# Order of the seven partial products in the opening block of each Strassen-style FFN group, and the matching semaphore table

A Trainium2 kernel in raw Bass, reviewed for correctness before it was run.

## The reference

~~~python
import jax, jax.numpy as jnp
from jax import lax
import numpy as np
D_MODEL = 1024
BATCH = 1
SEQ = 512
DEPTH = 2
DEC_BATCH = 8
DEC_SEQ = 1
PAST_LEN = 4096
PAGE_SIZE = 128
R_HEADS = 4
R_DK = 128
R_DV = 128
G_HEADS = 4
G_EXP = 128
G_DV = 128
M_INNER = 2 * D_MODEL
M_HEADS = 4
M_DH = M_INNER // M_HEADS
M_CONV = 4
QKV_BLOCK = 4
D_FF = 2816
CHUNK = 64
EPS = 1e-6
ROPE_BASE = 10000.0
N_EVEN = (DEPTH + 1) // 2
N_ODD = DEPTH // 2
EVEN_IN = 2 * R_HEADS * (R_DK + R_DV) + 2 * G_HEADS * (G_EXP + G_DV)
EVEN_OUT = R_HEADS * R_DV + G_HEADS * G_DV
kernel_name = 'hybrid_retention_hgrn2_mlstm_macaron_step'
def rmsnorm(x, g):
    xf = x.astype(jnp.float32)
    y = xf * lax.rsqrt(jnp.mean(xf * xf, axis=-1, keepdims=True) + EPS)
    return (y * g.astype(jnp.float32)).astype(x.dtype)
def head_norm(x, g, center):
    if center:
        x = x - jnp.mean(x, axis=-1, keepdims=True)
    return x * lax.rsqrt(jnp.mean(x * x, axis=-1, keepdims=True) + EPS) * g.astype(jnp.float32)
def swiglu(x, wg, wu, wd):
    return (jax.nn.silu(x @ wg) * (x @ wu)) @ wd
def rotary(x, pos):
    half = x.shape[-1] // 2
    inv = ROPE_BASE ** (-jnp.arange(half, dtype=jnp.float32) / half)
    ang = pos.astype(jnp.float32)[:, None] * inv[None, :]
    cos = jnp.cos(ang)[None, :, None, :]
    sin = jnp.sin(ang)[None, :, None, :]
    x1, x2 = x[..., :half], x[..., half:]
    return jnp.concatenate([x1 * cos - x2 * sin, x1 * sin + x2 * cos], axis=-1)
def chunk_len(T):
    return CHUNK if T % CHUNK == 0 else T
def to_chunks(x, L):
    B, T = x.shape[:2]
    return jnp.moveaxis(x.reshape((B, T // L, L) + x.shape[2:]), 1, 0)
def from_chunks(y):
    y = jnp.moveaxis(y, 0, 1)
    return y.reshape((y.shape[0], y.shape[1] * y.shape[2]) + y.shape[3:])
def retention_scan(q, k, v, S0, log_gamma):
    T = q.shape[1]
    L = chunk_len(T)
    idx = jnp.arange(L, dtype=jnp.float32)
    dec_in = jnp.exp(log_gamma[None, :] * (idx + 1.0)[:, None])
    dec_out = jnp.exp(log_gamma[None, :] * (L - 1.0 - idx)[:, None])
    diff = idx[:, None] - idx[None, :]
    dmat = jnp.where(diff[None] >= 0, jnp.exp(log_gamma[:, None, None] * jnp.maximum(diff, 0.0)[None]), 0.0)
    g_l = jnp.exp(log_gamma * L)
    def step(S, inp):
        qc, kc, vc = inp
        inter = jnp.einsum('blhk,bhkv->blhv', qc, S) * dec_in[None, :, :, None]
        scores = jnp.einsum('bthk,bshk->bhts', qc, kc) * dmat[None]
        intra = jnp.einsum('bhts,bshv->bthv', scores, vc)
        S_new = g_l[None, :, None, None] * S + jnp.einsum('bshk,bshv->bhkv', kc * dec_out[None, :, :, None], vc)
        return S_new, inter + intra
    S, ys = lax.scan(step, S0, (to_chunks(q, L), to_chunks(k, L), to_chunks(v, L)))
    return from_chunks(ys), S
def hgrn2_scan(q, k, logf, v, S0):
    T = q.shape[1]
    L = chunk_len(T)
    mask = jnp.tril(jnp.ones((L, L), dtype=bool))
    def step(S, inp):
        qc, kc, gc, vc = inp
        bcum = jnp.cumsum(gc, axis=1)
        inter = jnp.einsum('blhe,bhev->blhv', qc * jnp.exp(bcum), S)
        rel = bcum[:, :, None] - bcum[:, None, :]
        rel = jnp.where(mask[None, :, :, None, None], rel, -jnp.inf)
        scores = jnp.einsum('btshe,bshe->bhts', qc[:, :, None] * jnp.exp(rel), kc)
        intra = jnp.einsum('bhts,bshv->bthv', scores, vc)
        btot = bcum[:, -1]
        S_new = jnp.exp(btot)[..., None] * S + jnp.einsum('bshe,bshv->bhev', kc * jnp.exp(btot[:, None] - bcum), vc)
        return S_new, inter + intra
    S, ys = lax.scan(step, S0, (to_chunks(q, L), to_chunks(k, L), to_chunks(logf, L), to_chunks(v, L)))
    return from_chunks(ys), S
def mlstm_scan(q, k, v, ig, lf, C0, n0, m0):
    T = q.shape[1]
    L = chunk_len(T)
    mask = jnp.tril(jnp.ones((L, L), dtype=bool))
    def step(carry, inp):
        C, n, m = carry
        qc, kc, vc, ic, fc = inp
        b = jnp.cumsum(fc, axis=1)
        inter_log = b + m[:, None, :]
        dlog = b[:, :, None, :] - b[:, None, :, :] + ic[:, None, :, :]
        dlog = jnp.where(mask[None, :, :, None], dlog, -jnp.inf)
        m_row = jnp.maximum(inter_log, jnp.max(dlog, axis=2))
        w_inter = jnp.exp(inter_log - m_row)
        qk = jnp.einsum('bthk,bshk->btsh', qc, kc) * jnp.exp(dlog - m_row[:, :, None, :])
        num = w_inter[..., None] * jnp.einsum('bthk,bhkv->bthv', qc, C) + jnp.einsum('btsh,bshv->bthv', qk, vc)
        den = w_inter * jnp.einsum('bthk,bhk->bth', qc, n) + jnp.sum(qk, axis=2)
        den = jnp.maximum(jnp.abs(den), jnp.exp(-m_row))
        h = num / den[..., None]
        b_end = b[:, -1]
        s_log = b_end[:, None] - b + ic
        m_new = jnp.maximum(b_end + m, jnp.max(s_log, axis=1))
        a = jnp.exp(b_end + m - m_new)
        ws = jnp.exp(s_log - m_new[:, None])
        C_new = a[..., None, None] * C + jnp.einsum('bshk,bshv->bhkv', kc * ws[..., None], vc)
        n_new = a[..., None] * n + jnp.einsum('bshk,bsh->bhk', kc, ws)
        return (C_new, n_new, m_new), h
    (C, n, m), hs = lax.scan(step, (C0, n0, m0), (to_chunks(q, L), to_chunks(k, L), to_chunks(v, L), to_chunks(ig, L), to_chunks(lf, L)))
    return from_chunks(hs), C, n, m
def causal_conv(x, buf, w, b):
    T = x.shape[1]
    xp = jnp.concatenate([buf, x], axis=1)
    y = b + w[0] * xp[:, 0:T]
    for j in range(1, M_CONV):
        y = y + w[j] * xp[:, j:j + T]
    return y, xp[:, -(M_CONV - 1):]
def headwise(x, w):
    B, T, _ = x.shape
    xb = x.reshape(B, T, w.shape[0], w.shape[1])
    return jnp.einsum('btni,nio->btno', xb, w).reshape(B, T, -1)
def even_mixer(h, pos, S_ret0, S_hg0, w_in, w_out, ret_g, hg_g, lb):
    f32 = jnp.float32
    B, T, _ = h.shape
    widths = [R_HEADS * R_DK, R_HEADS * R_DK, R_HEADS * R_DV, R_HEADS * R_DV,
              G_HEADS * G_EXP, G_HEADS * G_EXP, G_HEADS * G_DV, G_HEADS * G_DV]
    splits = [int(s) for s in np.cumsum(widths)[:-1]]
    rq, rk, rv, rg, gq, gf, gi, gg = jnp.split(h @ w_in, splits, axis=-1)
    log_gamma = jnp.log(1.0 - 2.0 ** (-5.0 - jnp.arange(R_HEADS, dtype=f32)))
    q = rotary(rq.astype(f32).reshape(B, T, R_HEADS, R_DK), pos)
    k = rotary(rk.astype(f32).reshape(B, T, R_HEADS, R_DK), pos) * (R_DK ** -0.5)
    v = rv.astype(f32).reshape(B, T, R_HEADS, R_DV)
    o_r, S_ret = retention_scan(q, k, v, S_ret0.astype(f32), log_gamma)
    o_r = head_norm(o_r, ret_g, False).reshape(B, T, -1) * jax.nn.silu(rg.astype(f32))
    lbh = lb.reshape(G_HEADS, G_EXP)
    gf_ = gf.astype(f32).reshape(B, T, G_HEADS, G_EXP)
    logf = jnp.log(lbh + (1.0 - lbh) * jax.nn.sigmoid(gf_))
    kk = (1.0 - lbh) * jax.nn.sigmoid(-gf_)
    qq = jax.nn.silu(gq.astype(f32)).reshape(B, T, G_HEADS, G_EXP)
    vv = gi.astype(f32).reshape(B, T, G_HEADS, G_DV)
    o_g, S_hg = hgrn2_scan(qq, kk, logf, vv, S_hg0.astype(f32))
    o_g = head_norm(o_g, hg_g, False).reshape(B, T, -1) * jax.nn.sigmoid(gg.astype(f32))
    y = jnp.concatenate([o_r, o_g], axis=-1).astype(h.dtype) @ w_out
    return y, S_ret, S_hg
def odd_mixer(h, C0, n0, m0, conv0, w_in, conv_w, conv_b, wq, wk, wv, w_ig, b_ig, w_fg, b_fg, norm_g, skip, w_down):
    f32 = jnp.float32
    B, T, _ = h.shape
    xm, z = jnp.split(h @ w_in, 2, axis=-1)
    xc, conv_new = causal_conv(xm, conv0.astype(xm.dtype), conv_w, conv_b)
    xc = jax.nn.silu(xc)
    q = headwise(xc, wq)
    k = headwise(xc, wk)
    v = headwise(xm, wv)
    gate_in = jnp.concatenate([q, k, v], axis=-1)
    ig = (gate_in @ w_ig + b_ig).astype(f32)
    lf = jax.nn.log_sigmoid((gate_in @ w_fg + b_fg).astype(f32))
    rs = lambda a: a.astype(f32).reshape(B, T, M_HEADS, M_DH)
    hc, C, n, m = mlstm_scan(rs(q), rs(k) * (M_DH ** -0.5), rs(v), ig, lf, C0.astype(f32), n0.astype(f32), m0.astype(f32))
    hc = head_norm(hc, norm_g, True).reshape(B, T, M_INNER) + skip.astype(f32) * xc.astype(f32)
    y = (hc * jax.nn.silu(z.astype(f32))).astype(h.dtype) @ w_down
    return y, C, n, m, conv_new
def trunk(x, pos, s_ret, s_hg, s_C, s_n, s_m, s_conv, prm):
    lb_all = jnp.cumsum(jax.nn.softmax(prm['hg_lb_logits'].astype(jnp.float32), axis=0), axis=0)
    o_ret, o_hg, o_C, o_n, o_m, o_conv = [], [], [], [], [], []
    for layer in range(DEPTH):
        ng = prm['norm_g'][layer]
        x = x + 0.5 * swiglu(rmsnorm(x, ng[0]), prm['ffn_w_gate'][layer, 0], prm['ffn_w_up'][layer, 0], prm['ffn_w_down'][layer, 0])
        hn = rmsnorm(x, ng[1])
        if layer % 2 == 0:
            e = layer // 2
            y, sr, sh = even_mixer(hn, pos, s_ret[:, e], s_hg[:, e], prm['ev_w_in'][e], prm['ev_w_out'][e],
                                   prm['ret_norm_g'][e], prm['hg_norm_g'][e], lb_all[layer])
            o_ret.append(sr)
            o_hg.append(sh)
        else:
            o = layer // 2
            y, c, n, m, cv = odd_mixer(hn, s_C[:, o], s_n[:, o], s_m[:, o], s_conv[:, o],
                                       prm['ml_w_in'][o], prm['ml_conv_w'][o], prm['ml_conv_b'][o],
                                       prm['ml_w_q'][o], prm['ml_w_k'][o], prm['ml_w_v'][o],
                                       prm['ml_w_ig'][o], prm['ml_b_ig'][o], prm['ml_w_fg'][o], prm['ml_b_fg'][o],
                                       prm['ml_norm_g'][o], prm['ml_skip'][o], prm['ml_w_down'][o])
            o_C.append(c)
            o_n.append(n)
            o_m.append(m)
            o_conv.append(cv)
        x = x + y
        x = x + 0.5 * swiglu(rmsnorm(x, ng[2]), prm['ffn_w_gate'][layer, 1], prm['ffn_w_up'][layer, 1], prm['ffn_w_down'][layer, 1])
    y = rmsnorm(x, prm['final_norm_g'])
    st = lambda lst: jnp.stack(lst, axis=1).astype(x.dtype)
    return y, st(o_ret), st(o_hg), st(o_C), st(o_n), st(o_m), st(o_conv)
def setup_inputs(seed: int = 0) -> dict:
    key = jax.random.key(seed)
    ks = iter(list(jax.random.split(key, 40)))
    f32 = jnp.float32
    nrm = lambda shape, s: jax.random.normal(next(ks), shape, f32) * s
    gain = lambda shape: 1.0 + nrm(shape, 0.02)
    return {
        'x_prompt': nrm((BATCH, SEQ, D_MODEL), 1.0),
        'x_sample': nrm((DEC_BATCH, DEC_SEQ, D_MODEL), 1.0),
        'state_ret': nrm((DEC_BATCH, N_EVEN, R_HEADS, R_DK, R_DV), 0.1),
        'state_hgrn': nrm((DEC_BATCH, N_EVEN, G_HEADS, G_EXP, G_DV), 0.5),
        'state_mlstm_C': nrm((DEC_BATCH, N_ODD, M_HEADS, M_DH, M_DH), 0.05),
        'state_mlstm_n': nrm((DEC_BATCH, N_ODD, M_HEADS, M_DH), 0.05),
        'state_mlstm_m': nrm((DEC_BATCH, N_ODD, M_HEADS), 1.0),
        'state_mlstm_conv': nrm((DEC_BATCH, N_ODD, M_CONV - 1, M_INNER), 1.0),
        'norm_g': gain((DEPTH, 3, D_MODEL)),
        'final_norm_g': gain((D_MODEL,)),
        'ffn_w_gate': nrm((DEPTH, 2, D_MODEL, D_FF), D_MODEL ** -0.5),
        'ffn_w_up': nrm((DEPTH, 2, D_MODEL, D_FF), D_MODEL ** -0.5),
        'ffn_w_down': nrm((DEPTH, 2, D_FF, D_MODEL), D_FF ** -0.5),
        'ev_w_in': nrm((N_EVEN, D_MODEL, EVEN_IN), D_MODEL ** -0.5),
        'ev_w_out': nrm((N_EVEN, EVEN_OUT, D_MODEL), EVEN_OUT ** -0.5),
        'ret_norm_g': gain((N_EVEN, R_HEADS, R_DV)),
        'hg_norm_g': gain((N_EVEN, G_HEADS, G_DV)),
        'hg_lb_logits': nrm((DEPTH + 1, G_HEADS * G_EXP), 0.5),
        'ml_w_in': nrm((N_ODD, D_MODEL, 2 * M_INNER), D_MODEL ** -0.5),
        'ml_conv_w': nrm((N_ODD, M_CONV, M_INNER), 0.5),
        'ml_conv_b': nrm((N_ODD, M_INNER), 0.01),
        'ml_w_q': nrm((N_ODD, M_INNER // QKV_BLOCK, QKV_BLOCK, QKV_BLOCK), QKV_BLOCK ** -0.5),
        'ml_w_k': nrm((N_ODD, M_INNER // QKV_BLOCK, QKV_BLOCK, QKV_BLOCK), QKV_BLOCK ** -0.5),
        'ml_w_v': nrm((N_ODD, M_INNER // QKV_BLOCK, QKV_BLOCK, QKV_BLOCK), QKV_BLOCK ** -0.5),
        'ml_w_ig': nrm((N_ODD, 3 * M_INNER, M_HEADS), 0.3 * (3 * M_INNER) ** -0.5),
        'ml_b_ig': nrm((N_ODD, M_HEADS), 0.1),
        'ml_w_fg': nrm((N_ODD, 3 * M_INNER, M_HEADS), 0.3 * (3 * M_INNER) ** -0.5),
        'ml_b_fg': jnp.linspace(3.0, 6.0, M_HEADS, dtype=f32)[None, :] + nrm((N_ODD, M_HEADS), 0.01),
        'ml_norm_g': gain((N_ODD, M_HEADS, M_DH)),
        'ml_skip': gain((N_ODD, M_INNER)),
        'ml_w_down': nrm((N_ODD, M_INNER, D_MODEL), M_INNER ** -0.5),
    }
def reference(x_prompt, x_sample, state_ret, state_hgrn, state_mlstm_C, state_mlstm_n, state_mlstm_m, state_mlstm_conv,
              norm_g, final_norm_g, ffn_w_gate, ffn_w_up, ffn_w_down, ev_w_in, ev_w_out, ret_norm_g, hg_norm_g,
              hg_lb_logits, ml_w_in, ml_conv_w, ml_conv_b, ml_w_q, ml_w_k, ml_w_v, ml_w_ig, ml_b_ig, ml_w_fg,
              ml_b_fg, ml_norm_g, ml_skip, ml_w_down):
    prm = {'norm_g': norm_g, 'final_norm_g': final_norm_g, 'ffn_w_gate': ffn_w_gate, 'ffn_w_up': ffn_w_up,
           'ffn_w_down': ffn_w_down, 'ev_w_in': ev_w_in, 'ev_w_out': ev_w_out, 'ret_norm_g': ret_norm_g,
           'hg_norm_g': hg_norm_g, 'hg_lb_logits': hg_lb_logits, 'ml_w_in': ml_w_in, 'ml_conv_w': ml_conv_w,
           'ml_conv_b': ml_conv_b, 'ml_w_q': ml_w_q, 'ml_w_k': ml_w_k, 'ml_w_v': ml_w_v, 'ml_w_ig': ml_w_ig,
           'ml_b_ig': ml_b_ig, 'ml_w_fg': ml_w_fg, 'ml_b_fg': ml_b_fg, 'ml_norm_g': ml_norm_g,
           'ml_skip': ml_skip, 'ml_w_down': ml_w_down}
    f32 = jnp.float32
    bp, tp = x_prompt.shape[0], x_prompt.shape[1]
    z_ret = jnp.zeros((bp, N_EVEN, R_HEADS, R_DK, R_DV), f32)
    z_hg = jnp.zeros((bp, N_EVEN, G_HEADS, G_EXP, G_DV), f32)
    z_C = jnp.zeros((bp, N_ODD, M_HEADS, M_DH, M_DH), f32)
    z_n = jnp.zeros((bp, N_ODD, M_HEADS, M_DH), f32)
    z_m = jnp.zeros((bp, N_ODD, M_HEADS), f32)
    z_conv = jnp.zeros((bp, N_ODD, M_CONV - 1, M_INNER), x_prompt.dtype)
    pos_p = jnp.arange(tp, dtype=jnp.int32)
    y_prompt, ret_p, hg_p, C_p, n_p, m_p, conv_p = trunk(x_prompt, pos_p, z_ret, z_hg, z_C, z_n, z_m, z_conv, prm)
    pos_s = PAST_LEN + jnp.arange(x_sample.shape[1], dtype=jnp.int32)
    y_sample, ret_s, hg_s, C_s, n_s, m_s, conv_s = trunk(x_sample, pos_s, state_ret, state_hgrn, state_mlstm_C,
                                                         state_mlstm_n, state_mlstm_m, state_mlstm_conv, prm)
    return (y_prompt, y_sample, ret_p, hg_p, C_p, n_p, m_p, conv_p, ret_s, hg_s, C_s, n_s, m_s, conv_s)
_drawn_inputs = setup_inputs
def setup_inputs(seed=0):
    import zlib
    import numpy as np
    out = dict(_drawn_inputs(seed))
    spreads = {}
    factors = {'final_norm_g': 2.85,
     'ret_norm_g': 5.697,
     'hg_norm_g': 5.492,
     'ml_norm_g': 6.492,
     'ml_skip': 8.0}
    for name, (base, spread) in spreads.items():
        noise = np.random.default_rng([zlib.crc32(name.encode()), seed]).standard_normal(out[name].shape)
        drawn = base * np.exp(spread * noise) if base else spread * noise
        out[name] = __import__('jax').numpy.asarray(drawn.astype(out[name].dtype))
    for name, factor in factors.items():
        out[name] = (out[name] * factor).astype(out[name].dtype)
    return out
~~~

## The kernel before

This version passed the check below.

Parts that the change does not touch are left out, as marked.

~~~python
import math
from contextlib import ExitStack
import numpy as np
import concourse.bass as bass
from concourse import mybir
F32 = mybir.dt.float32
F32R = mybir.dt.float32r
U32 = mybir.dt.uint32
ALU = mybir.AluOpType
ACT = mybir.ActivationFunctionType
AX = mybir.AxisListType
P = 128
DM = 1024
KD = DM // P
TP = 512
NS = 8
T = TP + NS
HT = T // 2
NC = TP // P
FF = 2816
KF = FF // P
KU = KF // 2
NH = 4
MI = 2048
KM = MI // P
DH = MI // NH
PAST = 4096
EPS = 1e-6
BIG = 1e30
FB = KF // 2
STG = (0, 2)
NPS = (3, 1)
LEVELS = [64, 32, 16, 8, 4, 2, 1]
V_NORM, V_FIN, V_RET, V_HG, V_LB = 0, 48, 56, 60, 64
V1_ROWS = 76
V_CW, V_CB, V_MG, V_SK = 0, 64, 80, 96
V2_ROWS = 112
C_ID, C_CAUS, C_BD, C_SEL, C_EYE = 0, 128, 256, 288, 800
C_PERS = C_EYE + NS * NS
E_COS, E_SIN = 0, T
E_D = 2 * T
E_KDEC = E_D + NH * TP
E_MASK = E_KDEC + NC * NH
E_RESET = E_MASK + (len(LEVELS) + 1) * P
E_COLS = E_RESET + TP
def shape_tables():
# ... lines 47 to 75 left out
    ev[:, E_RESET:E_RESET + TP] = (np.arange(TP) % P != 0)[None]
    return pers, ev
def hybrid_trunk(nc, a, o):
    ctx = ExitStack()
    with ctx:
        sems = {}
        CARRY = {"o_qk": ("g_s", 32), "o_qke": ("g_cp", 32), "o_tok": ("g_le", 28), "o_tke": ("g_ee", 28), "o_e": ("g_lv", 28),
# ... lines 83 to 93 left out
        def S(name):
            name = CARRY[name][0] if name in CARRY else name
            if name not in sems:
                sems[name] = ctx.enter_context(nc.semaphore("s_" + name))
            return sems[name]
        def reach(name, n):
            return S(name), n + (CARRY[name][1] if name in CARRY else 0)
        def ld_count(u, j, elsewhere):
            return 8 * (u - elsewhere - j % 2) + 16
        base = (nc.sbuf_base + 63) // 64 * 64
        avail = nc.sbuf_usable_end - base
        cur = [0]
        def place(name, shape, dt=F32, at=None):
# ... lines 107 to 110 left out
            assert offset + size <= avail, (name, offset + size, avail)
            return nc.alloc_sbuf_tensor_at("m_" + name, list(shape), dt, offset=base + offset)
        x = place("x", [P, KD, T])
        pers = place("pers", [P, C_PERS])
# ... lines 115 to 136 left out
        NT = KD // 2
# ... lines 138 to 196 left out
        def halves(ap, n):
            return ap.rearrange("p (n a b) -> p n a b", a=2, b=LEVELS[n])
        EV = [(5, h) for h in range(NH)] + [(4, h) for h in range(NH)] + [(6, h) for h in range(NH)]
        EV += [(g, h) for h in range(NH) for g in (1, 0, 2)] + [(3, h) for h in range(NH)] + [(7, h) for h in range(NH)]
        HB = 10
        QS, QK, SS = 264, 328, 392
        OUT_E = (2, 1, 3, 0, 2, 1, 0, 3)
        cur[0] = h_at
        xm = place("xm", [P, KM, T])
        xc = place("xc", [P, KM, T])
        zz = place("zz", [P, KM, T])
        cbuf_at = cur[0]
        cbuf = place("cbuf", [P, KM, NS * 3])
        w4 = place("w4", [P, 3, KM, 4])
        gw = place("gw", [P, 2, KM, NS])
        tail = cur[0]
        c_stage = place("c_stage", [NS * 3, MI], at=tail)
        gwr = place("gwr", [P, 2, 3, KM, 4, 4], at=h_end)
        gwp = place("gwp", [P, KM, 4, 4], at=h_end + 6144)
        assert h_end + 6144 + 1024 <= h_at + 3 * KM * T * 4
        y_hi = place("y_hi", [P, KM, T], F32R, at=h_at)
        y_lo = place("y_lo", [P, KM, T], F32R, at=h_at + KM * T * 4)
        v8 = place("v8", [NS, 2, DH], at=cur[0])
        rows = place("rows", [P, 2, DH])
        n_tok = rows[32:32 + NS * NH, 0, :]
        neg_m = rows[96:96 + NH, 1, :]
        exp_m = rows[64:64 + NH, 1, :]
        h8 = place("h8", [P, DH])
        gc = place("gc", [P, NC, NH])
        wcol = place("wcol", [P, NC, NH])
        nmt = place("nmt", [P, NH])
        m4 = place("m4", [NH, 6, NS])
        b4 = place("b4", [NH, 4])
        ab = place("ab", [P, NH, 3, NS], at=211008)
        wks = place("wks", [P, NH, 4, NS], at=211392)
        nt = place("nt", [P, 4, NS * NH], at=211904)
        npo = place("npo", [P, NH * 4])
        vsum = place("vsum", [P, NC])
        s8 = place("s8", [P, 8])
        dg = place("dg", [NS, P], at=cbuf_at + 2304)
        assert base + cur[0] <= base + 211008
        npt = place("npt", [NH * 4, P], at=cbuf_at + 768)
        cur[0] = n_at
        mq = place("mq", [P, 4, T])
        mk = place("mk", [P, 4, T])
        k_tok = place("k_tok", [P, NC, DH])
        m_vtok = place("m_vtok", [P, NC, DH])
        assert cur[0] <= n_end
        cur[0] = h_at + 2 * KM * T * 4
        OS = 4
        o_raw = place("o_raw", [P, OS, 4 * P])
        o_hi = place("o_hi", [P, OS, 4 * P], F32R)
        o_lo = place("o_lo", [P, OS, 4 * P], F32R)
        assert cur[0] <= h_at + (2 * KM + 4 * (NH - 1)) * T * 4
        cur[0] = w_at
        CR = 5
        bd = place("bd", [P, 3, 4, P])
        conv_o = place("conv_o", [11, MI], at=cur[0])
        c_ring = place("c_ring", [P, CR, DH])
        md4 = place("md4", [P, NC, P])
        m_p = place("m_p", [P, 1280])
        st_c = place("st_c", [P, 2, DH])
        qcs = place("qcs", [P, 3, DH])
        assert cur[0] <= w_end
        qc = [qcs[:, 0, :], qcs[:, 1, :], qcs[:, 2, :], acc[:, 0:DH]]
        UR = 8
        u_ring = place("u_ring", [P, UR, DH], at=h_end)
        vb = [place("vb0", [P, DH], at=h_end + UR * DH * 4)[:, :], pers[:, C_SEL:C_SEL + DH]]
        g_parts, gsel = tmp[0][:, :], tmp[3][:, 0:2 * NH]
        gi4, lf4, gx4 = tmp[1][0:NH, :], tmp[2][0:NH, :], tmp[3][0:NH, :]
        negm_b, m_e = tmp[2][:, 0:TP], tmp[3][:, 0:TP]
        mqs = place("mqs", [P, 2, 4, NS], at=cbuf_at)
        pnk = place("pnk", [P, 4, 2 * NS], at=cbuf_at + 256)
        yst = place("yst", [P, 4, NS], at=cbuf_at + 512)
        yss = place("yss", [P, 4, NS], at=cbuf_at + 640)
        rd = place("rd", [P, NS], at=cbuf_at + 1280)
        aq = place("aq", [P, NS], at=cbuf_at + 1312)
        qkr = place("qkr", [P, NS], at=cbuf_at + 1344)
        v_scr = nc.dram_tensor("v_scr", (NH, NS, DH), F32).ap()
        e_scr = nc.dram_tensor("e_scr", (2, NS, NH * P), F32).ap()
        ps = ctx.enter_context(nc.psum_tensor("ps", [P, 8, 512], F32))
        y_bank = lambda c: (4, 6, 2, 0, 4)[c]
        y_scale = lbv[:, 0:2, :].rearrange("p a b -> p (a b)")
        def x_slot(d):
            return ps[:, 4 + 2 * (d % 2):6 + 2 * (d % 2), :].rearrange("p a t -> p (a t)")
        def pair(i):
            return ps[:, 2 * i:2 * i + 2, 0:HT]
        def two(ap):
            return ap.rearrange("p (a b) -> p a b", a=2)
        by_rstd, by_rstd_e = two(rstd[:, :]), w_raw[:, :, KD * P:KD * P + HT]
        ident = pers[:, C_ID:C_ID + P]
        NORM_OF = (0, 2, 3, 5)
        slot_e = lambda u: 2 if u == 2 else u % 2
        def evicted(u):
            own = [w for w in range(u + 1) if (EV[w][0] < 2) == (EV[u][0] < 2)]
            return S("e_ev" if EV[u][0] < 2 else "e_dv"), len(own)
        def shaped(u):
            return S("e_af"), len([w for w in range(u + 1) if EV[w][0] in (4, 5, 7)])
        def tile_cols(w, c):
            return w.rearrange("(k p) n -> p k n", p=P)[:, :, bass.ds(c * P, P)]
        first_unit, n_units = {}, 0
        for name, n in (("up0", 2 * NPS[0]), ("dn0", 16), ("in_e", 32), ("out_e", 8), ("up1", 2 * KF + 16),
                        ("up2", 2 * NPS[1]), ("dn2", 16), ("in_o", 32), ("out_o", 32), ("up3", 2 * KF), ("dn3", 16)):
            first_unit[name] = n_units
            n_units += n
        BLOCKS = [(q, c, i, f) for q in range(2) for c in range(2) for i, f in enumerate(range(c * FB if c else NPS[q], (c + 1) * FB))]
        FIRST = [[[w[0:2] for w in BLOCKS].index((q, c)) for c in range(2)] for q in range(2)]
        LAST = [[FIRST[q][c] + FB - (0 if c else NPS[q]) - 1 for c in range(2)] for q in range(2)]
        F0 = [KF * n for n in STG]
        DN = [first_unit[f"dn{n}"] for n in STG]
        PLAIN_END = [first_unit[f"up{n}"] + 2 * p for n, p in zip(STG, NPS)]
        X_R = (0, 4 * KD)
        NORM_S = [NORM_OF[n] for n in STG]
        A_LOT, B_LOT, C_LOT = 1, 2, 3
        X_, Y_, Z_, V_ = range(4)
        def lot(b, k):
            return 3 * b + k
        def product(b, k):
            q, c, i, f = BLOCKS[b]
            before = 7 * FIRST[q][c]
            if k in ("P7", "P3", "P4"):
                late = ("P7", "P1", "P3", "P4") if b < LAST[q][c] else ("P7", "P3", "P4")
                return before + 4 + 7 * i + late.index(k) + 1
            if i == 0:
                return before + ("P1", "P5", "P6", "P2").index(k) + 1
            return before + 4 + 7 * (i - 1) + ("P7", "P1", "P3", "P4", "P6", "P2", "P5").index(k) + 1
        def first_lot_products(b):
            return max(product(b, "P5"), product(b, "P6"))
        raw_set = lambda b: (BLOCKS[b][3] + 1 - BLOCKS[b][1]) % 2
        a_slot = lambda b: (BLOCKS[b][3] + 1) % 2
        part = lambda b: acc[:, b % 2 * HT:b % 2 * HT + HT]
        raw_loaded = lambda b: (S(f"f_ld{raw_set(b)}"), 32 * raw_set(b) + 64 * len([w for w in range(b + 1) if raw_set(w) == raw_set(b)]))
        raw_before = lambda b: [w for w in range(b) if raw_set(w) == raw_set(b)][-1]
        sbank = lambda b, k: ps[:, 4 * (BLOCKS[b][3] % 2) + k, 0:HT]
        W_ELSEWHERE = 2
        dn_pair = lambda c, d: ((2 + d) % 4, d % 2)[c]
        OUT_O = [(0, 0), (0, 1), (0, 2), (1, 0), (1, 1), (1, 2), (2, 0), (2, 1), (2, 2), (0, 3), (1, 3), (2, 3)]
        OUT_O += [(d, q) for d in range(3, KD) for q in range(4)]
        NU = NH * NS * 4
        done_by = {first_unit["out_o"] + 15: 0}
        for u in range(first_unit["out_o"] + 16, n_units + 1):
            if u < first_unit["up3"]:
                more = u % 2
            else:
                more = 2
            done_by[u] = min(NU, done_by[u - 1] + more)
        blocks_before = lambda u: done_by[u] if u in done_by else 0
        blocks_of = lambda u: range(blocks_before(u - 1), blocks_before(u))
        assert done_by[n_units - 1] == NU
        def c_block(n):
            h, b, k = n // (4 * NS), n // 4 % NS, n % 4
            return b, 0, h, slice(k * P, (k + 1) * P)
        def multiplied(n):
            return reach("c_qk", 3 * (n // 4) + n % 4) if n % 4 else reach("c_fa", n // 4 + 1)
        def even_blocks(u):
            c, i = divmod(u - first_unit["up1"], 2 * FB + KD)
            i = i + 2 * FB * c
            return (i // 2 - 1,) if i % 2 == 0 and 2 <= i < 2 + 4 * NS else ()
        slot_base = lambda i: 128 if i < 4 else 64
        kept_base = lambda i: 64 if i < 4 else 0
        X_STAGE = {"dn0": 1, "out_e": 2, "dn1": 3, "dn2": 4, "out_o": 5, "dn3": 6}
        GAIN = [V_NORM + KD * i for i in range(6)] + [V_FIN]
        block = ctx.enter_context(nc.Block())
        @block.sync
        def _(sp):
            rows = [(V_NORM, a["norm_g"].rearrange("l n (k p) -> (l n k) p", p=P), 0),
                    (V_FIN, a["final_norm_g"].rearrange("(k p) -> k p", p=P), 0),
                    (V_RET, a["ret_norm_g"].rearrange("a h p -> (a h) p"), 0),
                    (V_HG, a["hg_norm_g"].rearrange("a h p -> (a h) p"), 0),
                    (V_LB, a["hg_lb_logits"].rearrange("a (h p) -> (a h) p", p=P), 0),
                    (V_CW, a["ml_conv_w"].rearrange("a j (k p) -> (a j k) p", p=P), 1),
                    (V_CB, a["ml_conv_b"].rearrange("a (k p) -> (a k) p", p=P), 1),
                    (V_MG, a["ml_norm_g"].rearrange("a h (k p) -> (a h k) p", p=P), 1),
                    (V_SK, a["ml_skip"].rearrange("a (k p) -> (a k) p", p=P), 1)]
            for r0, src, i in rows:
                sp.dma_start(v_stage[r0:r0 + src.shape[0], i, :], src).then_inc(S("ld_vec"), 16)
            def load(u, slot, src, kt, first=False):
                if not first:
                    sp.wait_ge(S("w_lo"), u - 1)
                sp.dma_start(w_raw[:, slot, 0:kt * P].rearrange("p (k c) -> p k c", k=kt), src)\
                    .then_inc(S(f"ld_w{slot}"), 16)
            def ffn(n, early=False):
                wg, wu, wd = (a[k][n // 2, n % 2] for k in ("ffn_w_gate", "ffn_w_up", "ffn_w_down"))
                u0 = first_unit[f"up{n}"]
                for i in range(2 * KF):
                    if i >= 2:
                        load(u0 + i, i % 2, tile_cols((wg, wu)[i % 2], i // 2), KD)
                    update(u0 + i)
                down(f"dn{n}", wd, KU, True)
            def ffn_plain():
                wg, wu, wd = (a[k][0, 1] for k in ("ffn_w_gate", "ffn_w_up", "ffn_w_down"))
                wv = wd.rearrange("(k p) n -> p k n", p=P)
                for c in range(2):
                    u0 = first_unit["up1"] + c * (2 * FB + KD)
                    for i in range(2 * FB):
                        load(u0 + i, i % 2, tile_cols((wg, wu)[i % 2], c * FB + i // 2), KD)
                        even_update(u0 + i)
                    for d in range(KD):
                        load(u0 + 2 * FB + d, d % 2, wv[:, c * FB:(c + 1) * FB, d * P:(d + 1) * P], FB)
            def even_update(u):
                for m in even_blocks(u):
                    r, b, i = m // NS, m % NS, m % 4
                    if m == 0:
                        sp.wait_ge(S("w_mm"), first_unit["up1"])
                        sp.wait_ge(S("st_p_sent"), 16 * 2 * NH)
                        sp.wait_ge(S("e_sent"), 32)
                    if m >= 4:
                        sp.wait_ge(S(f"u_kept{i}"), 16 * (m // 4))
                    sp.dma_start(u_ring[:, i, :].rearrange("p (h v) -> p h v", h=NH),
                                 a[("state_ret", "state_hgrn")[r]][b, 0].rearrange("h k v -> k h v")).then_inc(S(f"u_slot{i}"), 16)
                    sp.dma_start(u_ring[:, 4 + i, :], e_scr[r, b:b + 1, :].to_broadcast([P, NH * P])).then_inc(S(f"u_slot{4 + i}"), 16)
            def update(u):
                for n in blocks_of(u):
                    if n % 4 == 0:
                        m = n // 4
                        if m >= 2:
                            sp.wait_ge(*reach("u_new", 4 * (m - 1)))
                        sp.dma_start(vb[m % 2], v_scr[m // NS, m % NS:m % NS + 1, :].to_broadcast([P, DH])).then_inc(S(f"ld_vb{m % 2}"), 16)
                    if n >= UR:
                        sp.wait_ge(S(f"u_kept{n % UR}"), kept_base(n % UR) + 16 * (n // UR))
                    sp.dma_start(u_ring[:, n % UR, :], a["state_mlstm_C"][c_block(n)]).then_inc(S(f"u_slot{n % UR}"), 16)
            def down(name, w, kt, with_update=False):
                wv = w.rearrange("(k p) n -> p k n", p=P)
                def body(i):
                    for j in range(4):
                        load(first_unit[name] + 4 * i + j, j % 2,
                             wv[:, (j % 2) * kt:(j % 2 + 1) * kt, bass.ds((2 * i + j // 2) * P, P)], kt)
                        if with_update:
                            update(first_unit[name] + 4 * i + j)
                if with_update:
                    for i in range(KD // 2):
                        body(i)
                else:
                    with nc.sync.Fori(0, KD // 2) as i:
                        body(i)
            def columns(name, w, n):
                with nc.sync.Fori(0, n // 4) as i:
                    for j in range(4):
                        load(first_unit[name] + 4 * i + j, j % 2, tile_cols(w, 4 * i + j), KD)
            def state_blocks(ms):
                for m in ms:
                    if m >= 4:
                        sp.wait_ge(S("st_q"), m - 3)
                    src = a["state_hgrn" if m < NS else "state_ret"][m % NS, 0]
                    sp.dma_start(e_ring[:, m % 4], src.rearrange("h k v -> k h v")).then_inc(S(f"u_slot{m % 4}"), 16)
# ... lines 442 to 539 left out
        def _(pool):
# ... lines 541 to 567 left out
            NL = len(LEVELS)
# ... lines 569 to 686 left out
        def _(act):
# ... lines 688 to 767 left out
            def first_copy(b):
                act.wait_ge(S("f_mm"), product(b, "P1"))
                nc.scalar.activation(sbank(b, Y_), sbank(b, X_), ACT.Copy).then_inc(S("f_dup"), 1)
            def second_copy(b):
                act.wait_ge(S("f_mm"), product(b, "P6"))
                nc.scalar.activation(sbank(b, Z_), sbank(b, Y_), ACT.Copy).then_inc(S("f_dup"), 1)
            def corner_copy(b):
                act.wait_ge(S("f_mm"), product(b, "P5"))
                nc.scalar.activation(part(b), sbank(b, V_), ACT.Copy).then_inc(S("f_dup"), 1)
            def gate(n):
# ... lines 778 to 1132 left out
            KS = DH ** -0.5
# ... lines 1134 to 1299 left out
        def _(dve):
# ... lines 1301 to 1379 left out
            def gate_first(b):
                dve.wait_ge(S("f_mm"), product(b, "P2"))
                v.tensor_tensor(tmp[BLOCKS[b][3] % 2][:, 0:HT], sbank(b, X_), rstd[:, 0:HT], ALU.mult)
            def up_second(b):
# ... lines 1384 to 1681 left out
            NL = len(LEVELS)
# ... lines 1683 to 1698 left out
            def evict(u):
                g, h = EV[u]
                if g < 2:
                    return
                if g == 7 and h < NH - 1:
                    dve.wait_ge(S("g_pv"), h + 1)
# ... lines 1705 to 2180 left out
        def _(pe):
# ... lines 2182 to 2189 left out
                        for t in range(2):
                            last = mm(out[:, t, :], w[:, j % 2, c], r[:, k0 + k, t * HT:(t + 1) * HT],
                                      start=start and k == 0 and n == 0, stop=stop and k == kt - 1 and n == 2)
                last.then_inc(S("w_mm"), 1)
            def norm_sums(s):
                pe.wait_ge(S("x_acc"), (KD + 1) * (s + 1))
                for t in range(2):
                    last = mm(pair(3)[:, t, :], ones[:, :], acc[:, t * HT:(t + 1) * HT], start=True, stop=True)
                last.then_inc(S("ssq"), 1)
            def first_units(name, s, last_pairs):
                u0 = first_unit[name]
                if s:
                    pe.wait_ge(S("x_add"), KD * s + last_pairs)
                    three(u0, 0, KD, 0, n_hi, n_lo, pair(0), True, True, "xn", KD * s)
                    norm_sums(s)
                    three(u0 + 1, 1, KD, 0, n_hi, n_lo, pair(1), True, True)
                three(u0 + 2, 2, KD, 0, n_hi, n_lo, pair(2), True, True)
                pe.wait_ge(S("std"), s + 1)
                three(u0 + 3, 3, KD, 0, n_hi, n_lo, pair(3), True, True)
            def up(n, s):
                u0 = first_unit[f"up{n}"]
                first_units(f"up{n}", s, 5 if s in (0, 5) else 7)
                with nc.tensor.Fori(1, KF // 2) as i:
                    for j in range(4):
                        three(u0 + 4 * i + j, j, KD, 0, n_hi, n_lo, pair(j), True, True)
            def down(name, kt, upd, hi, lo, ready, count):
                n = upd * KD // 4
                with nc.tensor.Fori(0, n) as i:
                    for j in range(4):
                        three(first_unit[name] + 4 * i + j, j, kt, (j % upd) * kt, hi, lo, pair(j // upd), j % upd == 0,
                              j % upd == upd - 1, ready if j < upd else None, count)
            pe.wait_ge(S("ones"), 1)
            pe.wait_ge(S("ld_pers"), 16)
            pe.wait_ge(S("ld_vec"), 9 * 16)
            nc.tensor.transpose(ps[:, 0, 0:V1_ROWS], v_stage[0:V1_ROWS, 0, :], ident[0:V1_ROWS, 0:V1_ROWS])
            nc.tensor.transpose(ps[:, 1, 0:V2_ROWS], v_stage[0:V2_ROWS, 1, :], ident[0:V2_ROWS, 0:V2_ROWS]).then_inc(S("vec_tr"), 1)
            pe.wait_ge(S("ld_x"), 5 * 16)
            def x_columns(d):
                if d == KD // 2:
                    pe.wait_ge(S("ld_x2"), 5 * 16)
                if d >= 2:
                    pe.wait_ge(S("x_add"), d - 1)
                for c in range(NC):
                    nc.tensor.transpose(x_slot(d)[:, c * P:(c + 1) * P], x_tok[:, c, d * P:(d + 1) * P], ident)
                nc.tensor.transpose(x_slot(d)[:, TP:T], x_tok[0:NS, NC, d * P:(d + 1) * P], ident[0:NS, 0:NS]).then_inc(S("x_tr"), 1)
            def plain(u, k):
                c = slice(k * P, (k + 1) * P)
                high, low = (early_hi, early_lo) if u in (2, 3) else (w_hi, w_lo)
                for n, (w, i) in enumerate(((high, 0), (high, 1), (low, 0))):
                    for t in range(2):
                        if k % 2 == 0 and t == 1:
                            r = (b12_hi, b12_lo)[i][:, k // 2, :]
                        else:
                            r = (s_hi, s_lo)[i][:, k // 2, k % 2 + t, :]
                        last = mm(pair(u % 4)[:, t, :], w[:, u % 2, c], r, start=k == 0 and n == 0, stop=k == KD - 1 and n == 2)
                return last
            for d in range(4):
                x_columns(d)
            for k in range(KD):
                if 4 <= k + 3 < KD:
                    x_columns(k + 3)
                pe.wait_ge(S("xn"), k + 1)
                for u in range(2):
                    if k == 0:
                        pe.wait_ge(S("w_lo"), u + 1)
                    last = plain(u, k)
                    if k == KD - 1:
                        last.then_inc(S("w_mm"), 1)
            norm_sums(0)
            for u in range(2, 2 * NPS[0]):
                pe.wait_ge(S("w_lo"), u + 1)
                if u == 3:
                    pe.wait_ge(S("std"), 1)
                if u >= 4:
                    pe.wait_ge(S(("g_r", "h_f")[u % 2]), u // 2 - 1)
                for k in range(KD):
                    last = plain(u, k)
                last.then_inc(S("w_mm"), 1)
            def sums(b, bank, w, at, i, start, stop):
                for j in range(NT):
                    c = slice(at + j * P, at + (j + 1) * P)
                    for n, (l, r) in enumerate(((w[0], s_hi), (w[0], s_lo), (w[1], s_hi))):
                        last = mm(sbank(b, bank), l[:, c], r[:, j, i, :], start=start and j == 0 and n == 0, stop=stop and j == NT - 1 and n == 2,
                                  skip_group_check=True)
                last.then_inc(S("f_mm"), 1)
            w_lot = lambda i: (w_hi[:, i, :], w_lo[:, i, :])
            def P1(b):
                q, c, i, f = BLOCKS[b]
                pe.wait_ge(S("f_lo"), lot(b, A_LOT))
                pe.wait_ge(S("h_f"), F0[q] + f - 1)
                if c and i < 2:
                    pe.wait_ge(S("x_r"), X_R[q] + KD - 2 + 2 * i)
                sums(b, X_, a_lot[a_slot(b)], NT * P, 0, True, True)
            def P2(b):
                sums(b, X_, a_lot[a_slot(b)], 2 * NT * P, 1, False, True)
            def P3(b):
                sums(b, Z_, w_lot(1), NT * P, 2, False, True)
            def P4(b):
                pe.wait_ge(S("f_t"), b + 1)
                sums(b, Y_, a_lot[a_slot(b)], 0, 6, False, True)
            def P5(b):
                pe.wait_ge(S("f_lo"), lot(b, B_LOT))
                q = BLOCKS[b][0]
                if b == FIRST[q][0]:
                    pe.wait_ge(S("f_tl"), NT * (q + 1))
                    pe.wait_ge(S("std"), NORM_S[q] + 1)
                sums(b, V_, w_lot(0), NT * P, 3, True, True)
            def P6(b):
                pe.wait_ge(S("f_lo"), lot(b, B_LOT))
                pe.wait_ge(S("f_dup"), 3 * b + 1)
                sums(b, Y_, w_lot(0), 0, 5, False, True)
            def P7(b):
                pe.wait_ge(S("f_lo"), lot(b, C_LOT))
                pe.wait_ge(S("f_dup"), 3 * b + 2)
                sums(b, Y_, w_lot(1), 0, 4, False, True)
            def ffn_s(q):
                for c in range(2):
                    for b in range(FIRST[q][c], LAST[q][c] + 1):
                        if b == FIRST[q][c]:
                            P1(b)
                            P5(b)
                            P6(b)
                            P2(b)
                            continue
                        P7(b - 1)
                        P1(b)
                        P3(b - 1)
                        P4(b - 1)
                        P6(b)
                        P2(b)
                        P5(b)
                    P7(b)
                    P3(b)
                    P4(b)
                    for d in range(KD):
                        if d >= 4 - 2 * c:
                            pe.wait_ge(S("x_r"), X_R[q] + KD * c + d - 3 + 2 * c)
                        three(DN[q] + KD * c + d, d, FB, 0, fh_hi, fh_lo, pair(dn_pair(c, d)), True, True,
                              "h_lo" if d == 0 else None, F0[q] + c * FB)
                        if q and c and d == 4:
                            pe.wait_ge(S("ld_conv"), 16)
                            for k in range(KM):
                                last = nc.tensor.transpose(ps[:, 5, k * NS * 3:(k + 1) * NS * 3], c_stage[:, k * P:(k + 1) * P], ident[0:NS * 3, 0:NS * 3])
                            last.then_inc(S("cbuf_tr"), 1)
            def ffn_plain():
                for c in range(2):
                    u0 = first_unit["up1"] + c * (2 * FB + KD)
                    for i in range(2 * FB):
                        first = c == 0 and i == 0
                        if first:
                            pe.wait_ge(S("x_add"), KD * NORM_OF[1] + 7)
                        if c == 0 and i == 3:
                            pe.wait_ge(S("std"), NORM_OF[1] + 1)
                        three(u0 + i, i, KD, 0, n_hi, n_lo, pair((2 * FB * c + i) % 4), True, True, "xn" if first else None, KD * NORM_OF[1])
                        if first:
                            norm_sums(NORM_OF[1])
                    for d in range(KD):
                        three(u0 + 2 * FB + d, d, FB, 0, fh_hi, fh_lo, pair(dn_pair(c, d)), True, True,
                              "h_lo" if d == 0 else None, KF + c * FB)
            def third_tiles():
                u0 = first_unit["up2"]
                for u in range(2):
                    pe.wait_ge(S("w_lo"), u0 + u + 1)
                    for k in range(KD):
                        if u == 0:
                            pe.wait_ge(S("xn"), KD * NORM_S[1] + k + 1)
                        last = plain(u, k)
                    last.then_inc(S("w_mm"), 1)
                    if u == 0:
                        norm_sums(NORM_S[1])
            ffn_s(0)
            NL = len(LEVELS)
            def hgrn_columns(h):
                pe.wait_ge(S("g_cp"), (NL + 1) * h)
                pe.wait_ge(S("g_qk"), 2 * h + 1)
                pe.wait_ge(*evicted(2 * NH + h))
                for c in range(NC):
                    nc.tensor.transpose(ps[:, 4, c * P:(c + 1) * P], gi[:, h, c * P:(c + 1) * P], ident)
                for c in range(NC):
                    last = nc.tensor.transpose(ps[:, 5, c * P:(c + 1) * P], e_y[:, c * P:(c + 1) * P], ident)
                last.then_inc(S("g_tr"), 1)
            def hgrn_update(h):
                pe.wait_ge(S("g_vt"), h + 1)
                if h == 1:
                    pe.wait_ge(S("es_ve"), 1)
                if h:
                    pe.wait_ge(S("st_out"), h)
                for c in range(NC):
                    last = mm(ps[:, 6, c * P:(c + 1) * P], e_tok[:, c, :], v_tok[:, c, :], start=True, stop=True)
                last.then_inc(S("g_u"), 1)
            def level(h, n):
                if n >= 2:
                    pe.wait_ge(S("g_cp"), (NL + 1) * h + n - 1)
                if n < NL:
                    pe.wait_ge(S("g_lv"), NL * h + n + 1)
                for c in range(NC):
                    cc = slice(c * P, (c + 1) * P)
                    l, r = (lev[n % 2][:, cc],) * 2 if n < NL else (gk[:, h, cc], gq[:, h, cc])
                    last = mm(ps[:, 4 + n % 2, cc], l, r, start=True, stop=True)
                last.then_inc(S("g_s"), 1)
            def hgrn_out(h):
                pe.wait_ge(S("g_cp"), (NL + 1) * (h + 1))
                pe.wait_ge(S("g_qk"), 2 * h + 2)
                pe.wait_ge(S("st_out"), h + 1)
                if h:
                    pe.wait_ge(S("g_sd"), h)
                for c in range(NC):
                    cc = slice(c * P, (c + 1) * P)
                    last = mm(ps[:, 7, cc], v_tok[:, c, :], e_w(h)[:, cc], start=True, stop=c == 0)
                    if c:
                        last = mm(ps[:, 7, cc], e_s[:, c - 1, :], e_x[:, cc], start=False, stop=True)
                last.then_inc(S("g_pv"), 1)
            def hgrn(h, k):
                if k == 0:
                    if h:
                        hgrn_out(h - 1)
                    if h < NH:
                        hgrn_columns(h)
                if k == 1:
                    if h < NH:
                        hgrn_update(h)
                        level(h, 0)
                        level(h, 1)
                    if h:
                        pe.wait_ge(S("g_o"), h)
                        mm(ps[:, 7, :], ones[:, :], sqb[:, :], start=True, stop=True).then_inc(S("g_ss"), 1)
                if k >= 2 and h < NH:
                    level(h, 2 * k - 2)
                    level(h, 2 * k - 1)
            def sample_values(r):
                if r:
                    pe.wait_ge(S("st_out"), 1)
                else:
                    pe.wait_ge(S("st_out"), NH)
                src = (rv, gi)[r]
                for h in range(NH):
                    last = nc.tensor.transpose(ps[0:NS, 6, h * P:(h + 1) * P], src[:, h, TP:T], ident)
                last.then_inc(S("es_v"), 1)
            def sample_keys(r):
                pe.wait_ge(S("es_q"), 2 - r)
                mm(ps[:, 0, QK + r * 32:QK + r * 32 + 32], ones[:, :], qks[:, r].rearrange("p h b -> p (h b)"), start=True, stop=True)\
                    .then_inc(S("es_k"), 1)
            def state_q(m):
# ... lines 2433 to 2777 left out
_OUTS = [("y_prompt", (1, TP, DM)), ("y_sample", (NS, 1, DM)), ("ret_p", (1, 1, NH, P, P)), ("hgrn_p", (1, 1, NH, P, P)),
# ... lines 2779 to 2781 left out
def kernel(**inputs):
# ... lines 2783 to 2787 left out
    for name, value in {**inputs, **tables}.items():
        value = np.ascontiguousarray(value)
        arrays["in_" + name] = value
        a[name] = nc.dram_tensor("in_" + name, value.shape, F32, kind="ExternalInput").ap()
    for name, shape in _OUTS:
        o[name] = nc.dram_tensor("out_" + name, shape, F32, kind="ExternalOutput").ap()
    hybrid_trunk(nc, a, o)
    r = _run(nc, [arrays], core_ids=[0])
    return tuple(r.results[0]["out_" + name] for name, _ in _OUTS)
~~~

## The change

Each split FFN block builds its gate and up projections from seven partial products in four PSUM banks, with copies from bank to bank in between. The change makes the opening block of a group issue both products of bank X_ back to back, P1 then P2, and only then P5 and P6. The table in `product` is renumbered to match, so every consumer of `f_mm` waits for the new position of its product. The gate's first half is then ready two products earlier.

~~~diff
--- before.py
+++ after.py
@@ -317,9 +317,9 @@
             if k in ("P7", "P3", "P4"):
                 late = ("P7", "P1", "P3", "P4") if b < LAST[q][c] else ("P7", "P3", "P4")
                 return before + 4 + 7 * i + late.index(k) + 1
             if i == 0:
-                return before + ("P1", "P5", "P6", "P2").index(k) + 1
+                return before + ("P1", "P2", "P5", "P6").index(k) + 1
             return before + 4 + 7 * (i - 1) + ("P7", "P1", "P3", "P4", "P6", "P2", "P5").index(k) + 1
         def first_lot_products(b):
             return max(product(b, "P5"), product(b, "P6"))
         raw_set = lambda b: (BLOCKS[b][3] + 1 - BLOCKS[b][1]) % 2
@@ -2306,11 +2306,11 @@
                 for c in range(2):
                     for b in range(FIRST[q][c], LAST[q][c] + 1):
                         if b == FIRST[q][c]:
                             P1(b)
+                            P2(b)
                             P5(b)
                             P6(b)
-                            P2(b)
                             continue
                         P7(b - 1)
                         P1(b)
                         P3(b - 1)
~~~

## The check

The check is the build for the chip, then a run in the instruction-level simulator with its race detector on. The run must end, and the outputs must be finite and agree with the reference within bounds. The ways it can end:

A. it passes
B. a data race: two accesses to the same memory (SBUF, PSUM or DRAM) that nothing orders, a PSUM bank conflict among them
C. a semaphore race: a wait that different increments can meet, or an increment or clear that is not ordered with a wait and can change what the wait sees
D. deadlock or hang: instructions wait on each other for ever, whether the build finds the cycle, the simulator stops, or the run times out
E. NaN or inf turns up in an output or on the way
F. wrong values: finite, but they differ from the reference by more than the check allows
G. a read of memory that was never written or still holds another tile's data, or an access out of bounds
H. the build refuses the kernel: no space, an operand or instruction that the hardware rules do not allow, or a check of the builder such as low-precision accumulation
I. the chip stops the program with an error

## The review, before the run

**Counts.** `sums` adds one to `f_mm` per product, all from the tensor engine in program order.

For an opening block the table now gives P1, P2, P5, P6 = before+1 to before+4, and `ffn_s` issues exactly that order. Each block still adds seven, so `before = 7 * FIRST[q][c]` holds for the openers b = 0, 8, 19 and 29. `first_lot_products` takes a max of P5 and P6. It moves from +3 to +4, which is right because P6, still the later of the two, is now at before+4. Safe.

**`f_dup`.** It gains three per block. P6 waits `3 * b + 1` and P7 waits `3 * b + 2`. The change does not touch the scalar engine's code, so the copies' relative order is unchanged. `first_copy` needs only P1, so no cycle appears.

**P2's operands.** They are `a_lot[a_slot(b)]` and `s_hi`/`s_lo` column 1. P1 waits `lot(b, A_LOT)` for the weight lot, and column 1 is already used by `plain`. The `f_tl` wait in P5 precedes the first use of columns 3, 5 and 6, so P2 does not need it. Safe.

**Banks left by `norm_sums`.** It uses `pair(3)`, banks 6 and 7. All four openers have odd f (3, 11, 1, 11), so X_, Y_, Z_, V_ are banks 4 to 7. P2 writes bank 4 only. P5 still waits for `std` before writing bank 7. Safe.

**Bank X_, the place that deserves the least trust.** Three engines touch it:
- P1 writes it with `start=True, stop=True`.
- The scalar engine's `first_copy` waits `product(b, "P1")`, then reads `sbank(b, X_)` into `sbank(b, Y_)`. It must see P1 alone, since P6, P7 and P4 accumulate on that copy in Y_.
- P2 adds into the same `sbank(b, X_)` with `start=False`.
- The vector engine's `gate_first` waits `product(b, "P2")` and reads it.

P2 contains no wait. Before the change it followed P6, whose `pe.wait_ge(S("f_dup"), 3 * b + 1)` is exactly "first_copy of block b is done". P2 was protected by the wait in its neighbour. The steady-state order keeps this, with `P6(b)` before `P2(b)`.

In the opener, P2 now follows P1 directly. For b = 0, P1 brings `f_mm` to 1 and releases the scalar copy of 260 columns from bank 4. The tensor engine goes straight into twelve accumulating matmuls for each of P2's operand sets, on the same bank and partitions. The first `f_dup` wait comes only at P6, after both P2 and P5. Nothing orders the copy's read before P2's writes.

**A second pair opens.** **A second pair to check.** `gate_first` at `f_mm` = 2 used to be ordered after `first_copy` through P6 and P2. That path is gone, but the vector read of bank 4 still follows the scalar read of bank 4: before `gate_first` the vector engine waits in `lot_low(b, C_LOT)` for `c_high(b)`, which the scalar engine issues after `first_copy(b)`. The Trainium skill's PSUM page counts two engines in one bank and quadrant as a collision, reads against reads included.

**Values if the overlap were let through.** Y_ would hold P1 plus some of P2, so the outputs would be finite but wrong. The race detector is on and reports the unordered accesses first, at block 0 of the first group. A `f_dup` wait inside P2, or P2 kept behind P6, would close it.

**Others.** Shapes, dtypes, allocations and `start`/`stop` flags are unchanged, so the build has no new reason to refuse. No new unwritten read appears. `f_mm` has one in-order incrementer, so no semaphore race follows.

A 2%, B 89%, C 2%, D 1%, E 1%, F 4%, G 0%, H 0%, I 1%.

Forecast: B

## The result

The version failed with a data race.

~~~text
PsumBankConflict: PSUM bank conflict (core 0): Activation READ(ps) and the earlier PE WRITE(ps) both use PSUM bank 4, partitions 0-31, and nothing orders them: the earlier instruction is PE instruction #356 and engine Activation is only synchronized with PE instructions through #344. Two engines may not access one 2048-byte PSUM bank within the same 32-partition quadrant at the same time, reads included and whether or not their bytes overlap (here partitions 0-127 on PE and 0-127 on Activation): the bank is one single-ported RAM per partition and the hardware does not arbitrate. On trn2 the NEFF runs to completion and NRT reports TRAINIUM_NC_ERROR_TYPE_PSUM_COLLISION (NRT_EXEC_COMPLETED_WITH_ERR, code 1004), a colliding read can return corrupted data and a colliding Activation or DVE write is mostly dropped; measured for every pairing of a PE write, an Activation read or write and a DVE read or write in one block, clean across quadrants and across banks. Order the two with a semaphore wait, or put them on different banks. (neuron-cc's scheduler fences such pairs, in a pass concourse does not run; Tile serializes the accesses to each PSUM bank.)
Prior Instruction I-10633 :  PE Matmult out=[dt.float32@ps_set+2048:[[4096, 128], [1, 260]]] in=[dt.float32r@m_s_hi_68_set+5720:[[7280, 128], [1, 260]], dt.float32r@m_a_lo0_74_set+1408:[[1536, 128], [1, 128]]] start_tensor_calc=False stop_tensor_calc=True tile_size=(128, 128) tile_position=(0, 0)  update:S[s_f_mm]++1
Current Instruction I-2817 : ACT Activation wait:S[s_f_mm]>=1 out=[dt.float32@ps_set+2560:[[4096, 128], [1, 260]]] in=[dt.float32@ps_set+2048:[[4096, 128], [1, 260]], 0, 1, 0] func=ActivationFunctionType.Copy  update:S[s_f_dup]++1
~~~

## The repair

A later version passed the same check. Against the failing version:

~~~diff
--- before.py
+++ after.py
@@ -2275,18 +2275,19 @@
             w_lot = lambda i: (w_hi[:, i, :], w_lo[:, i, :])
             def P1(b):
                 q, c, i, f = BLOCKS[b]
                 pe.wait_ge(S("f_lo"), lot(b, A_LOT))
                 pe.wait_ge(S("h_f"), F0[q] + f - 1)
                 if c and i < 2:
                     pe.wait_ge(S("x_r"), X_R[q] + KD - 2 + 2 * i)
                 sums(b, X_, a_lot[a_slot(b)], NT * P, 0, True, True)
             def P2(b):
+                pe.wait_ge(S("f_dup"), 3 * b + 1)
                 sums(b, X_, a_lot[a_slot(b)], 2 * NT * P, 1, False, True)
             def P3(b):
                 sums(b, Z_, w_lot(1), NT * P, 2, False, True)
             def P4(b):
                 pe.wait_ge(S("f_t"), b + 1)
                 sums(b, Y_, a_lot[a_slot(b)], 0, 6, False, True)
             def P5(b):
                 pe.wait_ge(S("f_lo"), lot(b, B_LOT))
                 q = BLOCKS[b][0]
~~~

## Why

The fault is the order of P1 and P2 in the opening block of `ffn_s`, together with a `P2` that holds no wait of its own:

`P1(b)` / `P2(b)` / `P5(b)` / `P6(b)`

P1 and P2 both write `sbank(b, X_)`. Between them the scalar engine must take P1's value alone:

`act.wait_ge(S("f_mm"), product(b, "P1"))`
`nc.scalar.activation(sbank(b, Y_), sbank(b, X_), ACT.Copy).then_inc(S("f_dup"), 1)`

This wait orders the copy after P1. Only the tensor engine can hold P2 back until the copy has read the bank. Before the change it did so indirectly: P6 carries `pe.wait_ge(S("f_dup"), 3 * b + 1)`, and P2 came after P6 in the same instruction stream. With P2 moved ahead of P5 and P6, no `f_dup` wait stands between P1 and P2.

The message fits block 0, count by count:
- The copy waits `s_f_mm>=1`. `product(0, "P1")` is 0 + 0 + 1 = 1, because `before` is 7 * FIRST[0][0] = 0.
- The bank is `4 * (BLOCKS[b][3] % 2) + X_`. Block 0 has f = NPS[0] = 3, so this is bank 4. The offset `ps_set+2048` is 4 * 512 floats.
- The PE instruction is the last matmul of P2. Its weight offset 1408 is 2 * NT * P + 3 * P = 1024 + 384, and its moving offset 5720 is 3 * 1820 + 260, that is j = 3 and i = 1. It has `start_tensor_calc=False`.
- The scalar engine is synchronized through PE #344, and the conflict is with #356. The difference is twelve, the NT * 3 = 12 matmuls of P2. So #344 is the end of P1 and all of P2 is unordered.

The repair adds one line to `P2`: `pe.wait_ge(S("f_dup"), 3 * b + 1)`. It cures the race. P2 now starts only after the first copy of its block has completed, so the copy reads P1 alone and no PE write meets it. It brings no deadlock: the wait printed in `first_copy` is for P1, which precedes P2 on the tensor engine, and the repaired version passed.

The same line also orders a second pair, which the failing version already ordered through the wait in `lot_low(b, C_LOT)`. `gate_first` reads the same bank once `f_mm` reaches P2's count. That count now arrives only after the copy, so the vector read follows the scalar read.

In the blocks that do not open a group the line adds nothing: `P6(b)` already stands before `P2(b)` there with the same wait.

The new order and the renumbered table in `product` stay in the repaired version, which passed. The table matches the issue order and has nothing to do with the fault.

The evidence does not show what values the failing version would have given. It does not show the other three opening blocks either, since the run stopped first. They run the same code without the wait.

## On a chip

It can do harm on a chip. The Trainium skill's page "PSUM — Partial Sum Buffer" measures a tensor-engine write meeting a scalar-engine read in one bank and quadrant as a collision error with mostly wrong data in the reader, and the checker's message names the same error and says that a colliding read can return corrupted data. By the code, even a copy that misses the collision but runs late would put P1 plus some or all of P2 into Y_; how often the two overlap on silicon is not shown.

## The review in hindsight

The review forecast B and named the pair that the tool reported. The deciding step was to see that "P2 contains no wait" and that it had been "protected by the wait in its neighbour", then to check that the neighbour now came later. It also placed the failure at block 0 and bank 4, both of which the message confirms, and proposed the wait that the repair uses.

One sentence is wrong in detail: "twelve accumulating matmuls for each of P2's operand sets". `sums` loops over NT = 4 and three operand pairs, so P2 is twelve matmuls in all. The message's step from #344 to #356 shows that number.

On `gate_first` against `first_copy`, the code still orders the two reads through the wait in `lot_low(b, C_LOT)`; the run stopped at the other pair and neither confirms nor denies it.

## What to carry to other kernels

When instructions of one engine are reordered, list the waits that each moved instruction used to inherit from those ahead of it. A matching table of increments is not enough: it tells consumers when data is ready and does not stop the producer from writing on. For each PSUM bank that is copied out between two accumulating products, look for a wait on the copy before the second product, and put that wait in the product that needs it.
